# PSUM bank assignment and the PE waits around the fifth input projection and the output tiles of the even and odd mixers

A Trainium2 kernel in raw Bass, reviewed for correctness before it was run.

## The reference

~~~python
import math
import jax, jax.numpy as jnp
from jax import lax
import numpy as np
D_MODEL = 1024
BATCH = 1
SEQ = 128
DEPTH = 2
DEC_BATCH = 1
DEC_SEQ = 256
PAST_LEN = 128
GRID_W = 64
N_EVEN = (DEPTH + 1) // 2
N_ODD = DEPTH // 2
D_A = D_MODEL // 2
D_B = D_MODEL - D_A
A_HEADS = 4
A_DK = D_A // A_HEADS
A_DV = D_A // A_HEADS
B_HEADS = 8
B_DH = D_B // B_HEADS
NA_ROWS = 8
NA_COLS = 16
CHUNK = 32
Q_BLOCK = 128
CONV_W = 3
D_FF = ((8 * D_MODEL // 3 + 127) // 128) * 128
N_MOD = 9
AB_IN = 5 * D_A + 3 * D_B
EPS = 1e-6
LB_MAX = 1.0 - 1e-4
kernel_name = "hybrid_hgrn2_natten_shortconv_diffusion_step"
def rmsnorm(x, g):
    xf = x.astype(jnp.float32)
    y = xf * lax.rsqrt(jnp.mean(xf * xf, axis=-1, keepdims=True) + EPS)
    return (y * g.astype(jnp.float32)).astype(x.dtype)
def adaln(cond, w, b):
    return (jax.nn.silu(cond) @ w + b)[:, None, :]
def mod_chunk(mod, i):
    return mod[..., i * D_MODEL:(i + 1) * D_MODEL]
def pre_norm(x, mod, j, g):
    return rmsnorm(x, g) * (1 + mod_chunk(mod, 3 * j + 1)) + mod_chunk(mod, 3 * j)
def post_residual(x, out, mod, j, g, w):
    return x + w * mod_chunk(mod, 3 * j + 2) * rmsnorm(out, g)
def swiglu(h, w_in, w_out):
    gate, up = jnp.split(h @ w_in, 2, axis=-1)
    return (jax.nn.silu(gate) * up) @ w_out
def hgrn2_lower_bounds(a_lb):
    p = jax.nn.softmax(a_lb.astype(jnp.float32), axis=0)
    return jnp.clip(jnp.cumsum(p, axis=0) - p[0], 0.0, LB_MAX)
def hgrn2_forget(z, lb):
    f = lb + (1.0 - lb) * jax.nn.sigmoid(z)
    log_f = jnp.maximum(jnp.log1p(-lb) + jax.nn.log_sigmoid(z), jnp.log(jnp.maximum(f, 1e-30)))
    k = (1.0 - lb) * jax.nn.sigmoid(-z)
    return log_f, k
def chunk_scan(q, k, v, log_f, s0):
    Bn, L, H, _ = q.shape
    n = L // CHUNK
    def chunks(t):
        return t.reshape(Bn, n, CHUNK, H, t.shape[-1]).transpose(1, 0, 3, 2, 4)
    causal = jnp.tril(jnp.ones((CHUNK, CHUNK), dtype=bool))[:, :, None]
    def step(S, blk):
        qc, kc, vc, gc = blk
        b = jnp.cumsum(gc, axis=2)
        diff = jnp.where(causal, b[:, :, :, None, :] - b[:, :, None, :, :], -jnp.inf)
        decay = jnp.exp(diff)
        att = jnp.einsum('bhtk,bhsk,bhtsk->bhts', qc, kc, decay)
        o = jnp.einsum('bhts,bhsv->bhtv', att, vc) + jnp.einsum('bhtk,bhkv->bhtv', qc * jnp.exp(b), S)
        b_end = b[:, :, -1:, :]
        S = (jnp.exp(b_end[:, :, 0, :])[..., None] * S
             + jnp.einsum('bhsk,bhsv->bhkv', kc * jnp.exp(b_end - b), vc))
        return S, o
    S, o = lax.scan(step, s0, (chunks(q), chunks(k), chunks(v), chunks(log_f)))
    return o.transpose(1, 0, 3, 2, 4).reshape(Bn, L, H, -1), S
def hgrn2_mixer(a_q, a_ffw, a_fbw, a_i, a_g, lb, gnorm, s0):
    Bn, L, _ = a_q.shape
    def heads(t):
        return t.astype(jnp.float32).reshape(Bn, L, A_HEADS, -1)
    q, v = heads(a_q), heads(a_i)
    logf_f, k_f = hgrn2_forget(heads(a_ffw), lb[0].reshape(A_HEADS, A_DK))
    logf_b, k_b = hgrn2_forget(heads(a_fbw), lb[1].reshape(A_HEADS, A_DK))
    o_f, s_f = chunk_scan(q, k_f, v, logf_f, s0[:, 0])
    def flip(t):
        return jnp.flip(t, axis=1)
    o_b, s_b = chunk_scan(flip(q), flip(k_b), flip(v), flip(logf_b), s0[:, 1])
    o = rmsnorm(o_f + flip(o_b), gnorm).reshape(Bn, L, D_A)
    o = o * jax.nn.silu(a_g.astype(jnp.float32))
    return o.astype(a_q.dtype), jnp.stack([s_f, s_b], axis=1)
def na_heads(t):
    Bn, L, _ = t.shape
    return t.reshape(Bn, L, B_HEADS, B_DH).transpose(0, 2, 1, 3)
def context_attention(q, k, v):
    Bn, H, L, dh = q.shape
    nb = L // Q_BLOCK
    scale = 1.0 / math.sqrt(dh)
    qb = q.reshape(Bn, H, nb, Q_BLOCK, dh).transpose(2, 0, 1, 3, 4)
    def blk(qi):
        s = jnp.einsum('bhqd,bhkd->bhqk', qi, k).astype(jnp.float32) * scale
        p = jax.nn.softmax(s, axis=-1).astype(v.dtype)
        return jnp.einsum('bhqk,bhkd->bhqd', p, v)
    o = lax.map(blk, qb)
    return o.transpose(1, 2, 0, 3, 4).reshape(Bn, H, L, dh)
def neighbourhood_attention(q, k, v, ck, cv, rpb):
    Bn, H, L, dh = q.shape
    rows = L // GRID_W
    wr = min(NA_ROWS, rows)
    scale = 1.0 / math.sqrt(dh)
    r = jnp.arange(rows)
    key_rows = jnp.clip(r - wr // 2, 0, rows - wr)[:, None] + jnp.arange(wr)[None, :]
    col = jnp.arange(GRID_W)
    c0 = jnp.clip(col - NA_COLS // 2, 0, GRID_W - NA_COLS)
    col_ok = (col[None, :] >= c0[:, None]) & (col[None, :] < c0[:, None] + NA_COLS)
    qg = q.reshape(Bn, H, rows, GRID_W, dh)
    kg = k.reshape(Bn, H, rows, GRID_W, dh)[:, :, key_rows]
    vg = v.reshape(Bn, H, rows, GRID_W, dh)[:, :, key_rows]
    s_loc = jnp.einsum('bhrqd,bhrjkd->bhrqjk', qg, kg).astype(jnp.float32) * scale
    r_idx = (key_rows - r[:, None] + NA_ROWS - 1)[:, None, :, None]
    c_idx = jnp.clip(col[None, :] - col[:, None], -(NA_COLS - 1), NA_COLS - 1) + NA_COLS - 1
    bias = rpb.astype(jnp.float32)[:, r_idx, c_idx[None, :, None, :]]
    s_loc = jnp.where(col_ok[:, None, :], s_loc + bias[None], -jnp.inf)
    s_loc = s_loc.reshape(Bn, H, rows, GRID_W, wr * GRID_W)
    s_ctx = jnp.einsum('bhrqd,bhcd->bhrqc', qg, ck).astype(jnp.float32) * scale
    p = jax.nn.softmax(jnp.concatenate([s_loc, s_ctx], axis=-1), axis=-1)
    p_loc = p[..., :wr * GRID_W].reshape(Bn, H, rows, GRID_W, wr, GRID_W).astype(v.dtype)
    p_ctx = p[..., wr * GRID_W:].astype(v.dtype)
    o = (jnp.einsum('bhrqjk,bhrjkd->bhrqd', p_loc, vg)
         + jnp.einsum('bhrqc,bhcd->bhrqd', p_ctx, cv))
    return o.reshape(Bn, H, L, dh)
def split_even(p):
    idx = [D_A, 2 * D_A, 3 * D_A, 4 * D_A, 5 * D_A, 5 * D_A + D_B, 5 * D_A + 2 * D_B]
    return jnp.split(p, idx, axis=-1)
def even_mixer_context(h, w_in, w_out, lb, gnorm):
    Bn, L, _ = h.shape
    a_q, a_ff, a_fb, a_i, a_g, b_q, b_k, b_v = split_even(h @ w_in)
    s0 = jnp.zeros((Bn, 2, A_HEADS, A_DK, A_DV), jnp.float32)
    o_a, s_fin = hgrn2_mixer(a_q, a_ff, a_fb, a_i, a_g, lb, gnorm, s0)
    q, k, v = na_heads(b_q), na_heads(b_k), na_heads(b_v)
    o_b = context_attention(q, k, v).transpose(0, 2, 1, 3).reshape(Bn, L, D_B)
    out = jnp.concatenate([o_a, o_b], axis=-1) @ w_out
    return out, s_fin, k, v
def even_mixer_latent(h, w_in, w_out, lb, gnorm, rpb, s_ctx, k_ctx, v_ctx):
    Bn, L, _ = h.shape
    a_q, a_ff, a_fb, a_i, a_g, b_q, b_k, b_v = split_even(h @ w_in)
    o_a, _ = hgrn2_mixer(a_q, a_ff, a_fb, a_i, a_g, lb, gnorm, s_ctx.astype(jnp.float32))
    o_b = neighbourhood_attention(na_heads(b_q), na_heads(b_k), na_heads(b_v), k_ctx, v_ctx, rpb)
    o_b = o_b.transpose(0, 2, 1, 3).reshape(Bn, L, D_B)
    return jnp.concatenate([o_a, o_b], axis=-1) @ w_out
def conv_mixer(h, w_in, conv_w, w_out):
    L = h.shape[1]
    b_gate, c_gate, xin = jnp.split(h @ w_in, 3, axis=-1)
    u = jnp.pad(c_gate * xin, ((0, 0), (CONV_W // 2, CONV_W // 2), (0, 0)))
    y = sum(conv_w[j] * u[:, j:j + L] for j in range(CONV_W))
    return (b_gate * y) @ w_out
def setup_inputs(seed: int = 0) -> dict:
    key = jax.random.key(seed)
    ks = jax.random.split(key, 24)
    D = D_MODEL
    def nrm(k, shape, s):
        return jax.random.normal(k, shape, jnp.float32) * s
    return {
        'x_prompt': nrm(ks[0], (BATCH, SEQ, D), 1.0),
        'x_sample': nrm(ks[1], (DEC_BATCH, DEC_SEQ, D), 1.0),
        'c': nrm(ks[2], (DEC_BATCH, D), 1.0),
        'state_hgrn': nrm(ks[3], (DEC_BATCH, N_EVEN, 2, A_HEADS, A_DK, A_DV), 0.5),
        'cache_k': nrm(ks[4], (DEC_BATCH, N_EVEN, B_HEADS, PAST_LEN, B_DH), 1.0),
        'cache_v': nrm(ks[5], (DEC_BATCH, N_EVEN, B_HEADS, PAST_LEN, B_DH), 1.0),
        'c_ctx': nrm(ks[6], (D,), 1.0),
        'mod_w': nrm(ks[7], (DEPTH, D, N_MOD * D), D ** -0.5),
        'mod_b': nrm(ks[8], (DEPTH, N_MOD * D), 0.02),
        'norm_pre': 1.0 + nrm(ks[9], (DEPTH, 3, D), 0.02),
        'norm_post': 1.0 + nrm(ks[10], (DEPTH, 3, D), 0.02),
        'ffn_w_in': nrm(ks[11], (DEPTH, 2, D, 2 * D_FF), D ** -0.5),
        'ffn_w_out': nrm(ks[12], (DEPTH, 2, D_FF, D), D_FF ** -0.5),
        'ab_w_in': nrm(ks[13], (N_EVEN, D, AB_IN), D ** -0.5),
        'ab_w_out': nrm(ks[14], (N_EVEN, D_A + D_B, D), (D_A + D_B) ** -0.5),
        'a_lb': nrm(ks[15], (N_EVEN, 2, D_A), 1.0),
        'a_gnorm': 1.0 + nrm(ks[16], (N_EVEN, A_DV), 0.02),
        'b_rpb': nrm(ks[17], (N_EVEN, B_HEADS, 2 * NA_ROWS - 1, 2 * NA_COLS - 1), 0.1),
        'cv_w_in': nrm(ks[18], (N_ODD, D, 3 * D), D ** -0.5),
        'cv_conv': nrm(ks[19], (N_ODD, CONV_W, D), CONV_W ** -0.5),
        'cv_w_out': nrm(ks[20], (N_ODD, D, D), D ** -0.5),
    }
def reference(x_prompt, x_sample, c, state_hgrn, cache_k, cache_v, c_ctx, mod_w, mod_b,
              norm_pre, norm_post, ffn_w_in, ffn_w_out, ab_w_in, ab_w_out, a_lb, a_gnorm,
              b_rpb, cv_w_in, cv_conv, cv_w_out):
    lb_all = hgrn2_lower_bounds(a_lb)
    xp, xs = x_prompt, x_sample
    new_s, new_k, new_v = [], [], []
    for l in range(DEPTH):
        mod_p = adaln(c_ctx[None, :], mod_w[l], mod_b[l])
        mod_s = adaln(c, mod_w[l], mod_b[l])
        xp = post_residual(xp, swiglu(pre_norm(xp, mod_p, 0, norm_pre[l, 0]), ffn_w_in[l, 0], ffn_w_out[l, 0]),
                           mod_p, 0, norm_post[l, 0], 0.5)
        xs = post_residual(xs, swiglu(pre_norm(xs, mod_s, 0, norm_pre[l, 0]), ffn_w_in[l, 0], ffn_w_out[l, 0]),
                           mod_s, 0, norm_post[l, 0], 0.5)
        hp = pre_norm(xp, mod_p, 1, norm_pre[l, 1])
        hs = pre_norm(xs, mod_s, 1, norm_pre[l, 1])
        j = l // 2
        if l % 2 == 0:
            op, s_fin, k_ctx, v_ctx = even_mixer_context(hp, ab_w_in[j], ab_w_out[j], lb_all[j], a_gnorm[j])
            new_s.append(s_fin)
            new_k.append(k_ctx)
            new_v.append(v_ctx)
            os_ = even_mixer_latent(hs, ab_w_in[j], ab_w_out[j], lb_all[j], a_gnorm[j], b_rpb[j],
                                    state_hgrn[:, j], cache_k[:, j], cache_v[:, j])
        else:
            op = conv_mixer(hp, cv_w_in[j], cv_conv[j], cv_w_out[j])
            os_ = conv_mixer(hs, cv_w_in[j], cv_conv[j], cv_w_out[j])
        xp = post_residual(xp, op, mod_p, 1, norm_post[l, 1], 1.0)
        xs = post_residual(xs, os_, mod_s, 1, norm_post[l, 1], 1.0)
        xp = post_residual(xp, swiglu(pre_norm(xp, mod_p, 2, norm_pre[l, 2]), ffn_w_in[l, 1], ffn_w_out[l, 1]),
                           mod_p, 2, norm_post[l, 2], 0.5)
        xs = post_residual(xs, swiglu(pre_norm(xs, mod_s, 2, norm_pre[l, 2]), ffn_w_in[l, 1], ffn_w_out[l, 1]),
                           mod_s, 2, norm_post[l, 2], 0.5)
    state_hgrn_new = jnp.stack(new_s, axis=1)
    cache_k_new = jnp.stack(new_k, axis=1)
    cache_v_new = jnp.stack(new_v, axis=1)
    return (xp, xs, state_hgrn_new, cache_k_new, cache_v_new)
_drawn_inputs = setup_inputs
def setup_inputs(seed=0):
    import zlib
    import numpy as np
    out = dict(_drawn_inputs(seed))
    spreads = {}
    factors = {'norm_post': 2.95, 'a_gnorm': 4.979, 'b_rpb': 5.025}
    for name, (base, spread) in spreads.items():
        noise = np.random.default_rng([zlib.crc32(name.encode()), seed]).standard_normal(out[name].shape)
        drawn = base * np.exp(spread * noise) if base else spread * noise
        out[name] = __import__('jax').numpy.asarray(drawn.astype(out[name].dtype))
    for name, factor in factors.items():
        out[name] = (out[name] * factor).astype(out[name].dtype)
    return out
~~~

## The kernel before

This version passed the check below.

Parts that the change does not touch are left out, as marked.

~~~python
from contextlib import ExitStack
import numpy as np
import concourse.bass as bass
from concourse import mybir
P = 128
D_MODEL, SEQ, DEC_SEQ, DEPTH = 1024, 128, 256, 2
NT = SEQ + DEC_SEQ
GROUPS = ((0, SEQ), (SEQ, NT))
KD = D_MODEL // P
D_FF = 2816
KF = D_FF // P
D_A = D_MODEL // 2
HEADS_A, HEADS_B, DH = 4, 8, 64
AB_IN = 8 * D_A
GRID_W, NA_COLS, NA_ROWS, ROWS = 64, 16, 8, DEC_SEQ // 64
RPB_W, RPB_H = 2 * NA_COLS - 1, 2 * NA_ROWS - 1
TOKS = NT // P
UNITS = HEADS_A * TOKS
EPS = 1e-6
LB_MAX = 1.0 - 1e-4
LEVELS = 7
INNER = 5
BLK = 32
SIGMOIDS = (16,)
PADDED = NT + 3
RING = 6
SUM_COLS = 16
NEG = -1e30
# ... lines 29 to 31 left out
ALU = mybir.AluOpType
ACT = mybir.ActivationFunctionType
AX = mybir.AxisListType
PAR_MOD, PAR_PRE, PAR_POST, PAR_CONV, PAR_LB, PAR_GN, PAR_COND = 0, 144, 192, 240, 264, 272, 273
PAR_ROWS = 289
SUBLAYERS = (("ffn", 0), ("even", 0), ("ffn", 1), ("ffn", 2), ("odd", 0), ("ffn", 3))
HALF = (0.5, 1.0, 0.5, 0.5, 1.0, 0.5)
BETWEEN = ("modB", "modD", "modE", "modH", "modJ")
MOD_GROUPS = {"mod0": 2, "modA": 4, "modB": 1, "modC": 1, "modD": 1, "modF": 3, "modE": 1, "modG": 3, "modH": 1,
              "modJ": 1}
SUMMED = {0: "modA", 2: "modF", 3: "modG"}
SUMMED_OUT = (0, 1, 3, 4, 6, 7)
SUMMED_IN = 10
FOLD_IN = {10: 0, 18: 1}
FOLD_OUT = {3: 2, 9: 3}
# ... lines 47 to 57 left out
OPEN_BANK = (7, 6, 4, 7)
MOD_BANK = {6: 6, 7: 5, 8: 6, 12: 6, 16: 6, 17: 6}
IN_SLOTS = {"ffn": 22, "even": 16, "odd": 12}
OUT_SLOTS = {"ffn": 12, "even": 4, "odd": 4}
# ... lines 62 to 99 left out
LAST_THREE = 9
# ... lines 101 to 127 left out
def trunk(nc, x_prompt, x_sample, c, state_hgrn, cache_k, cache_v, c_ctx, mod_w, mod_b, norm_pre, norm_post,
# ... lines 129 to 133 left out
    with ctx:
        def sb(name, shape, dt=F32):
            return ctx.enter_context(nc.sbuf_tensor(name, shape, dt))
        def sem(name):
            return ctx.enter_context(nc.semaphore(name))
        X = sb("X", [P, KD, NT])
        RAW = sb("RAW", [P, RING, 8, 256])
        WH = sb("WH", [P, 4, 8, P], F32R)
        WL = sb("WL", [P, 4, 8, P], F32R)
        TT = sb("TT", [P, 4, NT])
        SQ = sb("SQ", [P, 2, NT])
        with nc.sbuf_tensor("BELOW_KPL", [P, 512], F32):
            with nc.sbuf_tensor("KPL", [P, 4, P], F32R) as KPL:
                pass
        SUMS = sb("SUMS", [P, 3 * NT])
        ACC, ROOT, RSTD = (SUMS[:, i * NT:(i + 1) * NT] for i in range(3))
        IDENT = sb("IDENT", [P, P])
        ONES = sb("ONES", [P, P])
        LMASK = sb("LMASK", [P, LEVELS * P], I32)[:, 0:INNER * BLK].rearrange("p (l t) -> p l t", l=INNER)
        WINDOW = sb("WINDOW", [P, GRID_W])
        PAR = sb("PAR", [P, NT])
        COND = sb("COND", [P, KD, 32])
        ROWS = sb("ROWS", [P, 256])
        RED = ROWS[:, :].rearrange("p (q n) -> p q n", q=16)
        MOD = sb("MOD", [P, 144, 2])
        CA = sb("CA", [P, 6, KD, 2])
        CC = sb("CC", [P, 6, KD, 2])
        LBT = sb("LBT", [P, 4, 8])
        SMALL = sb("SMALL", [P, 3, 4])
        STAT = sb("STAT", [P, 8, TOKS])
        EPSC = sb("EPSC", [P, 16])[:, 0:1]
        with nc.sbuf_tensor("OUTF", [P, KD, NT], F32) as OUTF:
            with nc.sbuf_tensor("PARTS", [P, 1024], F32) as PARTS:
                pass
        HH = sb("HH", [P, KD, NT], F32R)
        HL = sb("HL", [P, KD, NT], F32R)
        MIX_WORDS = 17152
        with nc.sbuf_tensor("AH", [P, KF, NT], F32R) as AH:
            with nc.sbuf_tensor("AL", [P, KF, NT], F32R) as AL:
                pass
        with ExitStack() as over_mix:
            def under(name, *shape):
                return over_mix.enter_context(nc.sbuf_tensor(name, [P, *shape], F32R))
            BQH, BKH = under("BQH", 4, NT), under("BKH", 4, NT)
            under("BELOW_KPH", 4 * NT + 384)
            KPH = under("KPH", 4, P)
            under("BELOW_BQL", 512 + 5 * 4 * NT)
            BQL, BKL = under("BQL", 4, NT), under("BKL", 4, NT)
        with ExitStack() as over_conv:
            over_conv.enter_context(nc.sbuf_tensor("BELOW_HC", [P, MIX_WORDS - 2 * KD * NT], F32R))
            HCH, HCL = (over_conv.enter_context(nc.sbuf_tensor(n, [P, KD, NT], F32R)) for n in ("HCH", "HCL"))
        MIX = sb("MIX", [P, MIX_WORDS])
        W7 = sb("W7", [P, 2, 2, SUM_COLS])
        FOLD = sb("FOLD", [P, 32])
# ... lines 188 to 197 left out
        BQ, BK, BV = mix(0, 4, NT), mix(W15, 4, NT), mix(2 * W15, TOKS, 512)
        BIAS = [mix(3 * W15, 6, GRID_W), mix(AT0_BIAS, 6, GRID_W)]
        CV = mix(3 * W15 + 896, HEADS_B, DH)
        KP = SUMS[:, 0:512].rearrange("p (a b) -> p a b", a=4)
        STRIP_W = 5 * RPB_W + GRID_W
        STRIP = [ROWS[:, 0:STRIP_W], TT[:, 3, 0:STRIP_W]]
        SQ_ODD = SUMS[:, 0:2 * NT].rearrange("p (a b) -> p a b", a=2)
        AT0 = 3 * W15 + 1408
        QF, KFW, FF, FB, KBW, V, G = (mix(AT0 + i * W15, 4, NT) for i in range(7))
        VT = mix(AT0 + 5 * W15, TOKS, 512)
        CKR = TT[:, :, :].rearrange("p a b -> p (a b)")[:, 0:512]
        QB = BK
        ATT = mix(2 * W15, UNITS, P)
        ATTD = mix(3 * W15, UNITS, BLK)
        ST = mix(3 * W15 + 384, 8, P)
        OUTM = mix(AT0 + 2 * W15, KD, NT)
        KS = G.rearrange("p h n -> p (h n)").rearrange("p (u t) -> p u t", u=UNITS)
        KJ = TT[:, :, :].rearrange("p a b -> p (a b)")
        KTOK = TT[:, :, :].rearrange("p a b -> p (a b)")[:, 0:1024].rearrange("p (h j t) -> p h j t", h=2, j=4)
        KOUT = SQ[:, :, :].rearrange("p a b -> p (a b)")[:, 0:512]
        CB, CG = mix(0, KD, PADDED), mix(KD * PADDED, KD, PADDED)
        U = mix(2 * KD * PADDED, 2, PADDED)
        Y = mix((2 * KD + 2) * PADDED, PADDED)
        OUTC = mix((2 * KD + 3) * PADDED + 1, KD, NT)
        XS = mix(0, TOKS, D_MODEL)
        XSQ = mix(TOKS * D_MODEL, TOKS, D_MODEL)
        PS = TT[:, 0:1, :].rearrange("p a (t n) -> p (a t) n", t=3)
        bank = [ctx.enter_context(nc.psum_tensor(f"bank{i}", [P, 512], F32)) for i in range(8)]
# ... lines 226 to 313 left out
        AB_ORDER = [10, 11, 12, 13, 14, 15, 2, 3, 4, 5, 0, 1, 6, 7, 8, 9]
        def used(st, n, b):
            return 4 + 2 * stages[st]["m"] + half_of(st, n, b) + 1
        HURRIED = ("in0", "in1", "in2", "in3", "in4", "out4", "in5")
# ... lines 318 to 367 left out
        def pe_half(e, st, jj, xh, xl, nk, out, first, last, i=0, steps=None):
            H = 2 * stages[st]["m"] + jj
# ... lines 370 to 382 left out
        def pe_four(e, st, outs, order, high_ready, ready, tail, high, low):
            H = 2 * stages[st]["m"]
            kh = [(H + b) % 4 for b in range(4)]
            for kk in order[:len(order) - tail]:
# ... lines 387 to 397 left out
                for b in range(4):
                    e.matmul(outs[b], WH[:, kh[b], kk, :], low(kk), start=False, stop=False)
                yield
            for kk in order[len(order) - tail:]:
                high_ready(kk)
                ready(kk)
            for b in range(4):
                for kk in order[len(order) - tail:]:
                    last = kk == order[-1]
                    e.matmul(outs[b], WH[:, kh[b], kk, :], high(kk), start=False, stop=False)
                    e.matmul(outs[b], WH[:, kh[b], kk, :], low(kk), start=False, stop=False)
                    mm = e.matmul(outs[b], WL[:, kh[b], kk, :], high(kk), start=False, stop=last)
                mm.then_inc(half_used, 1)
            yield
        def cols3(t):
            return t[:, 0:NT]
        def rows_of(n):
# ... lines 415 to 418 left out
        def h_home(s, d):
            return TT[:, d % 2 if s == 0 else d // 7, :] if s == 0 or d % 2 == 0 or d == 7 else cols3(bank[7])
        def sum_out(B, k):
            return B[:, 0:6 * SUM_COLS].rearrange("p (t k n) -> p t k n", t=TOKS, k=2)[:, :, k, 0]
        def partial(s, q):
            t = SUMS if q < SUMMED_IN else PARTS
            return t[:, 512 * (q % 2):512 * (q % 2) + 512].rearrange("p (c n) -> p c n", c=2)
        def fold_bank(k):
            return bank[7 if k < 2 else k]
        def folds_before(s):
            return summed_before(s) // 4
        hh = lambda kk: HH[:, kk, :]
        hl = lambda kk: HL[:, kk, :]
        def ab_bank(tau):
            return bank[tau % 4 if tau < 12 else tau % 2 if tau < 24 else 4 + tau % 4]
        def head_block(u):
            r = u % 6
            return 2 * (u // 6) + r % 2, r // 2
        def score_bank(u):
            return bank[(4, 2, 5, 3)[u % 4]]
        def weights_of(u):
            h, i = head_block(u)
            return (SQ, SQ_ODD)[h % 2][:, (i + 1) % 2, :]
        def attention_proj(step):
            part = 4 * (step % 2)
            if any(step in (at, at + 1) for at in SIGMOIDS):
                return 12 + step // 2 + step % 2, range(KD)
            if any(step in (at + 2, at + 3) for at in SIGMOIDS):
                return None
            return 12 + step // 2, range(part, part + 4)
        def two_halves(t, other, at, blocks, b, left=0, right=None):
            a, z = t.rearrange("p h n -> p (h n)"), other.rearrange("p h n -> p (h n)")
            step = z.offset - a.offset + (b if right is None else right) - left
            return bass.AP(tensor=a.tensor, offset=a.offset + at + left, ap=[a.ap[0], [2 * b, blocks], [step, 2], [1, b]])
        def level_bank(lv):
# ... lines 454 to 543 left out
        def _(act):
# ... lines 545 to 573 left out
            def mod_rows_out(g):
                B = bank[MOD_BANK[g]]
# ... lines 576 to 578 left out
            def mod_cols_out(g):
                B = bank[MOD_BANK[g]]
# ... lines 581 to 604 left out
            def high_parts(s):
                if s:
                    act.wait_ge(coef_ready, 3 * s + 2)
                for d in range(KD):
# ... lines 609 to 616 left out
                    act.wait_ge(h_scaled, 8 * s + d + 1)
                    for g, (t0, t1) in enumerate(GROUPS):
                        a = act.activation(HH[:, d, t0:t1], h_source(s, d)[:, t0:t1], ACT.Identity,
                                           bias=MOD[:, 24 * s + d, g:g + 1], scale=CA[:, s, d, g:g + 1])
                    a.then_inc(h_hi, 1)
                    if s and d in range(1, 7):
                        act.wait_ge(h_ready, 8 * s + d - 1)
                        for g, (t0, t1) in enumerate(GROUPS):
                            a = act.activation(TT[:, 2 + d % 2, t0:t1], h_source(s, d)[:, t0:t1], ACT.Identity,
                                               bias=MOD[:, 24 * s + d, g:g + 1], scale=CA[:, s, d, g:g + 1])
                        a.then_inc(h_full, 1)
                    if SUBLAYERS[s][0] == "ffn" and d == (0 if s else 7):
                        act.activation(STAT[:, 7, 0:1], EPSC[:], ACT.Silu)
            def tile_squares(s, st, n, b, d):
                act.wait_ge(half_used, used(st, n, b))
                B = bank[4 + d % 4]
                o2, y2 = (ACC[:], RSTD[:]) if d == 0 else (SQ[:, d % 2, :], TT[:, 2 + d % 2, :])
                if d == 0 and s in SUMMED:
                    act.wait_ge(mod_reduced, summed_before(s) + SUMMED_IN)
                if d >= 3:
                    act.wait_ge(sq_added, 6 * s + d - 2)
                act.activation(o2, cols3(B), ACT.Square).then_inc(out_sq, 1)
                if d == 0:
                    act.wait_ge(coef_ready, 3 * s + 3)
                if s == 5 or d == 7:
                    return
                if d >= 3:
                    act.wait_ge(y_added, 6 * s + d - 2)
                for g, (t0, t1) in enumerate(GROUPS):
                    a = act.activation(y2[:, t0:t1], B[:, t0:t1], ACT.Square, scale=CC[:, s, d, g:g + 1])
                a.then_inc(out_sqy, 1)
            def tile_scaled(s, OUT, d):
                for g, (t0, t1) in enumerate(GROUPS):
                    a = act.activation(OUT[:, d, t0:t1], bank[4 + d % 4][:, t0:t1], ACT.Copy,
                                       scale=CC[:, s, d, g:g + 1])
                a.then_inc(out_done, 1)
            def out_tile(s, OUT, st, n, b, d):
                tile_squares(s, st, n, b, d)
                tile_scaled(s, OUT, d)
            def x_rows_out(n):
                act.wait_ge(x_rows, n + 1)
                act.activation(rows_of(n), bank[1 + n % 3][:], ACT.Copy).then_inc(x_copied, 1)
            def turnover(s, OUT, n):
                st = f"out{s}"
                nxt = ahead(act, split_act, s, "out", n)
                if s not in SUMMED:
                    out_tile(s, OUT, st, n, 0, 6)
                nxt[0]()
                tile_squares(s, st, n, 1, 7)
                if s == 5:
                    nxt[1]()
                    x_rows_out(0)
                    x_rows_out(1)
                    tile_scaled(s, OUT, 7)
                    root(sum_out(bank[0], 0), 0, (stat_done, 2 * s + 1))
                    for at in range(2, 2 * TOKS):
# ... lines 673 to 677 left out
                act.wait_ge(xy_done, 8 * s + 8)
                tile_scaled(s, OUT, 7)
                high_parts(s + 1)
            def ffn(s):
                f, st = SUBLAYERS[s][1], f"in{s}"
                def pair(i, j):
# ... lines 684 to 686 left out
                    for b in range(2):
                        nxt[0][b]()
                        act.wait_ge(half_used, i * 12 + used(st, j, b))
                        act.wait_ge(gated, i * 6 + (base + b + 1))
                        act.activation(TT[:, b, :], cols3(bank[b]), ACT.Silu).then_inc(silu_done, 1)
                    nxt[1][0]()
                    nxt[1][1]()
# ... lines 694 to 716 left out
            def even(s):
                def proj(tau):
# ... lines 719 to 723 left out
                    if part in (3, 7):
# ... lines 725 to 728 left out
                        act.activation(dst[:, 0:2, :], ab_bank(tau - 1)[:].rearrange("p (t n) -> p t n", t=2),
                                       ACT.Copy).then_inc(proj_out, 1)
                        act.activation(dst[:, 2, :], ab_bank(tau)[:, 0:256], ACT.Copy).then_inc(proj_out, 1)
                        halves_ahead[0]()
                        halves_ahead[1]()
                        return
                    B = ab_bank(tau)
                    if part == 4:
                        act.wait_ge(half_used, used(f"in{s}", tau // 2, tau % 2))
                        act.wait_ge(diag_mm, 3)
                        act.activation(G[:, q, :], cols3(B), ACT.Silu).then_inc(proj_out, 1)
                        halves_ahead[tau % 2]()
                        return
# ... lines 742 to 747 left out
                    if part == 6:
# ... lines 749 to 751 left out
                        return
                    act.activation({0: QF, 1: FF, 2: FB}[part][:, q, :], cols3(B), ACT.Copy).then_inc(proj_out, 1)
                def gate_sigmoids(w):
                    z, k = (FF, FB)[w], (KFW, KBW)[w]
# ... lines 756 to 819 left out
                for lv in range(LEVELS):
# ... lines 821 to 825 left out
                    if lv == 6:
                        act.wait_ge(v_stored, 16)
                        B = level_bank(5)[:, 0:UNITS * BLK].rearrange("p (u t) -> p u t", u=UNITS)
# ... lines 829 to 833 left out
                for c in range(2):
                    B = bank[c][:, 0:384].rearrange("p (u t) -> p u t", t=64)
# ... lines 836 to 852 left out
                for h in range(HEADS_A):
                    act.wait_ge(o_mm, h + 1)
                    if h >= 2:
                        act.wait_ge(o_stat, h - 1)
                    act.activation(SQ[:, h % 2, :], cols3(bank[h]), ACT.Square).then_inc(o_sq, 1)
                    act.activation(FF[:, h, :], cols3(bank[h]), ACT.Copy).then_inc(o_copied, 1)
                    if h >= 1:
                        head_root(h - 1)
# ... lines 861 to 870 left out
            def odd(s):
                def conv_hi(d):
                    act.wait_ge(conv_done, d + 1)
                    for g, (t0, t1) in enumerate(GROUPS):
                        a = act.activation(HCH[:, d, t0:t1], CG[:, d, t0 + 1 + g:t1 + 1 + g], ACT.Copy)
                    a.then_inc(cat_hi, 1)
                for tau in range(24):
                    if tau % 2 == 0:
                        halves = ahead(act, split_act, s, "in", tau // 2)
                        halves[0]()
                        if tau >= 18:
                            conv_hi(tau - 18)
                        halves[1]()
                    elif tau >= 19:
                        conv_hi(tau - 18)
                    d = tau % 8
                    if tau < 16:
                        act.wait_ge(half_used, used(f"in{s}", tau // 2, tau % 2))
                        dst = (CB if tau < 8 else CG)[:, d, :]
                        for g, (t0, t1) in enumerate(GROUPS):
                            a = act.activation(dst[:, t0 + 1 + g:t1 + 1 + g], bank[tau % 4][:, t0:t1], ACT.Copy)
                        a.then_inc(proj_out, 1)
                    if tau == 3:
                        mod_rows_out(between(s))
                    if tau == 4:
                        mod_cols_out(between(s))
                conv_hi(6)
                conv_hi(7)
                for n in range(3):
                    for b in range(2):
                        ahead(act, split_act, s, "out", n)[b]()
                        out_tile(s, OUTC, f"out{s}", n, b, 2 * n + b)
                turnover(s, OUTC, 3)
# ... lines 904 to 912 left out
        def _(dve):
            dve.sem_inc(gated, 2)
            dve.sem_inc(act_ready, 2)
            def x_tiles(d0, d1):
                for d in range(d0, d1):
                    dve.wait_ge(x_turned, d + 1)
                    dve.tensor_copy(X[:, d, :], cols3(bank[1 + d % 4])).then_inc(x_set, 1)
            x_tiles(0, 4)
            dve.wait_ge(tp_done, 1)
# ... lines 922 to 955 left out
            def mod_sums(s, q, steps):
# ... lines 957 to 972 left out
                if steps[-1] == KD - 1:
# ... lines 974 to 976 left out
                    dve.tensor_reduce(RED[:, q, :], a.rearrange("p g (b i) -> p (g b) i", i=32), AX.X, ALU.add,
                                      apply_transpose=True).then_inc(mod_reduced, 1)
            def one_over(at, n):
                dve.wait_ge(root_done, n)
                dve.reciprocal(STAT[:, at + 1, :], STAT[:, at, :]).then_inc(rstd_done, 1)
            def scaled(s, d):
                if s and d == 1:
                    dve.wait_ge(out_done, 4 + 8 * s)
                if d >= 2:
                    dve.wait_ge(h_hi, 8 * s + d - 1)
                    dve.wait_ge(h_full, 8 * s + d - 1)
                dve.tensor_tensor(h_home(s, d), X[:, d, :], cols3(bank[5]), ALU.mult).then_inc(h_scaled, 1)
            def full(s, d):
                dve.wait_ge(h_scaled, 8 * s + d + 1)
# ... lines 991 to 995 left out
                x.then_inc(h_full, 1)
            def low(s, d):
                dve.wait_ge(h_full, 8 * s + d + 1)
                dve.wait_ge(h_hi, 8 * s + d + 1)
                dve.tensor_tensor(HL[:, d, :], TT[:, 2 + d % 2, :], HH[:, d, :].bitcast(F32),
                                  ALU.subtract).then_inc(h_ready, 1)
            def add_terms(s, d, OUT):
                if d == 0 and s == 5:
                    return
                if d == 0:
                    if s in SUMMED:
                        dve.wait_ge(mod_reduced, summed_before(s) + SUMMED_IN)
                    dve.wait_ge(out_done, 4 + 8 * s + 1)
                    dve.tensor_tensor(ROOT[:], X[:, 0, :], OUT[:, 0, :], ALU.mult).then_inc(xy_done, 1)
                    dve.wait_ge(coef_ready, 3 * s + 3)
                    last = CC[:, s, 7, :].rearrange("p (g n) -> p g n", n=1).broadcast_to([P, 2, SUM_COLS])
# ... lines 1012 to 1020 left out
                dve.tensor_tensor(RSTD[:], RSTD[:], TT[:, 2 + d % 2, :], ALU.add).then_inc(y_added, 1)
                dve.wait_ge(out_done, 4 + 8 * s + d + 1)
                dve.wait_ge(xy_added, 6 * s + d - 1)
                dve.tensor_tensor(TT[:, 0, :], X[:, d, :], OUT[:, d, :], ALU.mult).then_inc(xy_done, 1)
                dve.wait_ge(xy_done, 8 * s + d + 1)
                dve.tensor_tensor(ROOT[:], ROOT[:], TT[:, 0, :], ALU.add).then_inc(xy_added, 1)
            def scaled_y(OUT, d):
                return OUT[:, d, :] if d else cols3(bank[3])
            def scale_y(s, OUT, d):
                dve.wait_ge(row_bcast, 2 * s + 2)
                dve.wait_ge(out_done, 4 + 8 * s + d + 1)
                dve.tensor_tensor(scaled_y(OUT, d), OUT[:, d, :], cols3(bank[4]), ALU.mult).then_inc(y_scaled, 1)
            def add_y(OUT, d, n):
                dve.wait_ge(y_scaled, n)
                dve.tensor_tensor(X[:, d, :], X[:, d, :], scaled_y(OUT, d), ALU.add).then_inc(x_new, 1)
            def turnover(s, OUT, n):
                if s not in SUMMED:
                    add_terms(s, 6, OUT)
                else:
                    split_dve(dve, f"in{s + 1}", 1, 8)[0]()
                if s < 5:
                    dve.wait_ge(out_sq, 8 * s + 8)
                    dve.tensor_tensor(TT[:, 1, :], X[:, 7, :], cols3(bank[7]), ALU.mult).then_inc(xy_done, 1)
                    if s not in SUMMED:
                        split_dve(dve, f"in{s + 1}", 1, 8)[0]()
# ... lines 1046 to 1129 left out
                            add_terms(s, 2 * (n // 3) + b, OUTF)
                turnover(s, OUTF, 11)
            def even(s):
                def proj(tau):
                    halves_ahead = ahead(dve, split_dve, s, "in", tau // 2)
                    if AB_ORDER[tau // 2] // 2 not in (3, 7):
                        halves_ahead[tau % 2]()
                    elif tau % 2:
                        halves_ahead[0]()
                        halves_ahead[1]()
                def proj_low(tau):
                    part, q = divmod(AB_ORDER[tau // 2] * 2 + tau % 2, 4)
                    B = bank[tau % 4]
                    dve.wait_ge(proj_out, tau + 1)
                    if part == 5:
                        dve.tensor_tensor(BQL[:, q, 0:SEQ], B[:, 0:SEQ], BQH[:, q, 0:SEQ].bitcast(F32), ALU.subtract)
                        dve.tensor_tensor(in_rows(BQL[:, q, :]), mirrored(B), in_rows(BQH[:, q, :].bitcast(F32)),
                                          ALU.subtract).then_inc(proj_lo, 1)
                    else:
                        dve.tensor_tensor(KPL[:, q, :], B[:, 0:SEQ], KPH[:, q, :].bitcast(F32), ALU.subtract)
                        dve.tensor_tensor(BKL[:, q, 0:DEC_SEQ], B[:, SEQ:NT], BKH[:, q, 0:DEC_SEQ].bitcast(F32),
                                          ALU.subtract).then_inc(proj_lo, 1)
                ticks = [0]
                def tick(x):
                    x.then_inc(prep, 1)
# ... lines 1155 to 1176 left out
                for step in range(24 + 1):
                    u = step
                    if u < 24:
# ... lines 1180 to 1189 left out
                        dve.tensor_reduce(top, score_bank(u)[:, 0:NT if i else P], AX.X,
                                          ALU.max, negate=True).then_inc(s_max, 1)
                        dve.wait_ge(s_max, 2 * u + 1)
                        dve.tensor_scalar(top, top, DH ** -0.5, None, ALU.mult).then_inc(s_max, 1)
# ... lines 1194 to 1265 left out
                for h in range(HEADS_A):
                    dve.wait_ge(st_mm, h + 1)
                    B = bank[(4, 7)[h % 2]]
# ... lines 1269 to 1288 left out
                def head_scale(h):
                    dve.wait_ge(o_gated, h + 1)
                    dve.wait_ge(o_bcast, h + 1)
                    dve.tensor_tensor(FF[:, h, :], FF[:, h, :], cols3(bank[h]), ALU.mult).then_inc(o_step, 1)
                head_gate(0)
                for h in range(1, HEADS_A):
# ... lines 1295 to 1392 left out
        def _(pe):
# ... lines 1394 to 1458 left out
            def open_turn(n):
                pick = IDENT[:].rearrange("p (q r) -> p q r", r=32)[:, :, 0:2]
                pe.wait_ge(open_rows, n + 1)
                pe.matmul(bank[OPEN_BANK[n]][:, 0:8].rearrange("p (q g) -> p q g", g=2),
                          ROWS[:, n % 2 * P:n % 2 * P + P], pick, start=True, stop=True).then_inc(open_turned, 1)
            def mod_turn(g):
                pick = IDENT[:].rearrange("p (q r) -> p q r", r=32)[:, :, 0:2]
                B = bank[MOD_BANK[g]]
# ... lines 1467 to 1473 left out
            def fold(s, k):
                B = fold_bank(k)
                if k == 0:
                    pe.wait_ge(out_done, 4 + 8 * s)
                    if s == 0:
                        pe.wait_ge(open_cols, 4)
# ... lines 1480 to 1501 left out
            def first_four(s):
                steps = pe_four(pe, f"in{s}", [cols3(bank[b]) for b in range(4)], range(KD),
                                lambda kk: pe.wait_ge(h_hi, 8 * s + kk + 1),
                                lambda kk: pe.wait_ge(h_ready, 8 * s + kk + 1), 1, hh, hl)
                next(steps)
                if s == 0:
# ... lines 1508 to 1531 left out
            def last_turnover(s):
# ... lines 1533 to 1539 left out
                pe.wait_ge(out_sq, 8 * s + 8)
                sums(bank[0], SQ[:, 1, :], ones, at, closes=True).then_inc(stat_done, 1)
                pe.wait_ge(out_done, 4 + 8 * s + 7)
                for n in range(TOKS):
                    turned(OUTF, n, 4, out_rows)
                for n in range(TOKS, 2 * TOKS):
                    pe.wait_ge(x_copied, n - 2)
                    turned(X, n, 1, x_rows)
                    if n == TOKS:
                        pe.wait_ge(out_done, 4 + 8 * s + 8)
                    pe.wait_ge(y_ready, n - 2)
                    turned(OUTF, n, 4, out_rows)
            def turnover(s):
# ... lines 1553 to 1556 left out
                if s not in SUMMED:
                    early_sums(s)
                pe.wait_ge(out_done, 4 + 8 * s + 7)
                mod_four(st, range(1))
                pe.wait_ge(out_sq, 8 * s + 8)
                sums(bank[0], SQ[:, 1, :], lambda t: W7[:, group(t), :, :].rearrange("p k n -> p (k n)"),
                     lambda t: slice(2 * t * SUM_COLS, 2 * (t + 1) * SUM_COLS), closes=True).then_inc(stat_done, 1)
                mod_four(st, range(1, 2))
                pe.wait_ge(xy_done, 8 * s + 8)
                sums(bank[1], TT[:, 1, :], lambda t: CC[:, s, 7, group(t):group(t) + 1].broadcast_to([P, SUM_COLS]),
                     lambda t: sum_at(t, 0), closes=True).then_inc(stat_done, 1)
                mod_four(st, range(2, 3))
                pe.wait_ge(rstd_done, 2 * s + 2)
# ... lines 1570 to 1574 left out
            def ffn(s):
                f, st = SUBLAYERS[s][1], f"in{s}"
                def pair(i, j):
# ... lines 1578 to 1583 left out
                    for b in range(2):
                        pe.wait_ge(silu_done, i * 6 + (base + b + 1))
                        pe_half(pe, st, 2 * j + b, hh, hl, 8, cols3(bank[b]), True, True, i)
                    for b in range(2):
                        pe.wait_ge(gated, i * 6 + (base + b + 1))
                        pe_half(pe, st, 2 * j + 2 + b, hh, hl, 8, cols3(bank[2 + b]), True, True, i)
                        if b == 0 and j in FOLD_IN and s in SUMMED:
                            fold(s, FOLD_IN[j])
# ... lines 1592 to 1595 left out
                def half(i, h):
                    j, b = slot_of(st, h)
                    r, t = j % 3, (2 * (j // 3) + b) % 4
                    if r == 0:
                        pe.wait_ge(out_done, i * 4 + (8 * s + 2 * (j // 3) + b + 1))
                    if b == 0:
                        pe.wait_ge(act_ready, 2 + 22 * f + min(8 * r + 8, KF))
                    if j == 3 and b == 1 and s in SUMMED:
                        pe.wait_ge(mod_cols, first_group(SUMMED[s]) + 2)
                    if h == 23 and s in SUMMED:
                        early_sums(s)
                    pe_half(pe, st, h, lambda kk: AH[:, 8 * r + kk, :], lambda kk: AL[:, 8 * r + kk, :], out_nk(st, j),
                            cols3(bank[4 + t]), r == 0, r == 2, i)
                    if b == 0 and s in SUMMED and j in FOLD_OUT and 4 * FOLD_OUT[j] < summed_slots(s):
                        fold(s, FOLD_OUT[j])
                if s in SUMMED:
                    for h in range(24):
                        half(0, h)
                    pe.wait_ge(mod_cols, between(s + 1))
                else:
                    with pe.Fori(0, 2) as i:
                        for h in range(12):
                            half(i, h)
                turnover(s)
            def out_four(s, order, at, tail, high, low):
                pe.wait_ge(out_done, 8 * s + 4)
                return pe_four(pe, f"out{s}", [cols3(bank[4 + b]) for b in range(4)], order,
                               lambda kk: pe.wait_ge(cat_hi, at(kk)), lambda kk: pe.wait_ge(cat_ready, at(kk)), tail, high, low)
            def out_small(s, high, low):
                for n in range(2, 4):
                    for b in range(2):
                        d = 2 * n + b
                        pe.wait_ge(out_done, 8 * s + d + 1)
                        pe_half(pe, f"out{s}", d, high, low, 8, cols3(bank[4 + d % 4]), True, True)
            def even(s):
                def proj(tau, steps=None):
                    if steps and steps[0]:
                        pe_half(pe, f"in{s}", tau, hh, hl, 8, cols3(ab_bank(tau)), True, True, steps=steps)
                        return
                    if tau in (24, 25):
                        pe.wait_ge(s_exp, tau - 1)
                    elif tau == 26:
                        pe.wait_ge(p_copied, 24)
                    elif tau == 27:
                        pe.wait_ge(ob_done, 4)
                    else:
                        pe.wait_ge(proj_out, tau - 1 if tau in range(14, 24) else tau - 3)
                    if tau in range(4, 12):
                        pe.wait_ge(proj_lo, tau - 3)
                    part = AB_ORDER[tau // 2] // 2
                    if part not in (3, 7):
                        pe_half(pe, f"in{s}", tau, hh, hl, 8, cols3(ab_bank(tau)), True, True, steps=steps)
                        return
                    j = tau // 2
                    H = 2 * (stages[f"in{s}"]["m"] + j)
                    k = H % 4
                    pe.wait_ge(half_ready, H + 2)
                    for t in ((0, 1), (2,))[tau % 2]:
                        out = ab_bank(tau)[:, (t % 2) * 256:(t % 2) * 256 + 256].rearrange("p (b n) -> p b n", b=2)
                        tok = slice(t * P, (t + 1) * P)
                        for kk in range(KD):
# ... lines 1657 to 1699 left out
                def values(u):
                    h, i = 2 * (u // 6), head_block(u)[1]
                    if i == 0:
                        for b in range(2):
                            pe.matmul(bank[7][DH * b:DH * b + DH, 0:P], BV[:, 0, (h + b) * DH:(h + b + 1) * DH],
                                      weights_of(u - 1 + b)[:, 0:P], start=True, stop=True).then_inc(pv_done, 1)
                        return
                    for t in range(3):
# ... lines 1708 to 1829 left out
                for h in range(HEADS_A):
# ... lines 1831 to 1838 left out
                    if h >= 1:
                        head_stat(h - 1)
                steps = out_four(s, (4, 5, 6, 7, 0, 1, 2, 3), lambda kk: kk - 4 + 1 if kk >= 4 else 4 + kk + 1, 4, hh, hl)
                next(steps)
                head_stat(HEADS_A - 1)
                head_spread(0)
                head_spread(1)
                next(steps)
                head_spread(2)
                head_spread(3)
                for _ in steps:
                    pass
                out_small(s, hh, hl)
                turnover(s)
            def odd(s):
                first_four(s)
                for tau in range(4, 24):
                    if tau >= 20:
                        pe.wait_ge(conv_step, 4 * (tau - 20) + 1)
                    elif tau >= 4:
                        pe.wait_ge(proj_out, 32 + tau - 3)
                    pe_half(pe, f"in{s}", tau, hh, hl, 8, cols3(bank[tau % 4]), True, True)
                    if tau == 4:
                        mod_turn(between(s))
                for _ in out_four(s, range(KD), lambda kk: 8 + kk + 1, 1, lambda kk: HCH[:, kk, :], lambda kk: HCL[:, kk, :]):
                    pass
                out_small(s, lambda kk: HCH[:, kk, :], lambda kk: HCL[:, kk, :])
                turnover(s)
            pe.sem_inc(silu_done, 2)
            pe.sem_inc(out_done, 4)
            pe.wait_ge(cond_ready, 1)
            open_piece(0)
            pe.wait_ge(rstd_done, 1)
            spread(bank[5], 6)
# ... lines 1873 to 1876 left out
_INS = ['x_prompt', 'x_sample', 'c', 'state_hgrn', 'cache_k', 'cache_v', 'c_ctx', 'mod_w', 'mod_b', 'norm_pre',
        'norm_post', 'ffn_w_in', 'ffn_w_out', 'ab_w_in', 'ab_w_out', 'a_lb', 'a_gnorm', 'b_rpb', 'cv_w_in',
        'cv_conv', 'cv_w_out']
_OUTS = [(1, 128, 1024), (1, 256, 1024), (1, 1, 2, 4, 128, 128), (1, 1, 8, 128, 64), (1, 1, 8, 128, 64)]
def kernel(**inputs):
# ... lines 1882 to 1887 left out
    for name, a in given.items():
        arrays[f"in_{name}"] = a
        args.append(nc.dram_tensor(f"in_{name}", a.shape, mybir.dt.from_np(a.dtype), kind="ExternalInput").ap())
    for i, shape in enumerate(_OUTS):
        args.append(nc.dram_tensor(f"out_{i}", shape, F32, kind="ExternalOutput").ap())
# ... lines 1893 to 1896 left out
~~~

## The change

The change lets TensorE run on without waiting for bank 0 to be drained after the first four input projections of the even and odd mixers. Projection 4 goes to the idle bank 4, so its `proj_out` and `proj_lo` waits are dropped. In the odd mixer, output tile 0 moves to bank 0. Tile 4 then finds bank 4 free and needs no wait for tile 0 to be evacuated.

~~~diff
--- before.py
+++ after.py
@@ -429,9 +429,15 @@
             return summed_before(s) // 4
         hh = lambda kk: HH[:, kk, :]
         hl = lambda kk: HL[:, kk, :]
         def ab_bank(tau):
+            if tau == 4:
+                return bank[4]
             return bank[tau % 4 if tau < 12 else tau % 2 if tau < 24 else 4 + tau % 4]
+        def conv_bank(tau):
+            return bank[4 if tau == 4 else tau % 4]
+        def out_bank(s, d):
+            return bank[0 if s == 4 and d == 0 else 4 + d % 4]
         def head_block(u):
             r = u % 6
             return 2 * (u // 6) + r % 2, r // 2
         def score_bank(u):
@@ -628,9 +634,9 @@
                     if SUBLAYERS[s][0] == "ffn" and d == (0 if s else 7):
                         act.activation(STAT[:, 7, 0:1], EPSC[:], ACT.Silu)
             def tile_squares(s, st, n, b, d):
                 act.wait_ge(half_used, used(st, n, b))
-                B = bank[4 + d % 4]
+                B = out_bank(s, d)
                 o2, y2 = (ACC[:], RSTD[:]) if d == 0 else (SQ[:, d % 2, :], TT[:, 2 + d % 2, :])
                 if d == 0 and s in SUMMED:
                     act.wait_ge(mod_reduced, summed_before(s) + SUMMED_IN)
                 if d >= 3:
@@ -646,9 +652,9 @@
                     a = act.activation(y2[:, t0:t1], B[:, t0:t1], ACT.Square, scale=CC[:, s, d, g:g + 1])
                 a.then_inc(out_sqy, 1)
             def tile_scaled(s, OUT, d):
                 for g, (t0, t1) in enumerate(GROUPS):
-                    a = act.activation(OUT[:, d, t0:t1], bank[4 + d % 4][:, t0:t1], ACT.Copy,
+                    a = act.activation(OUT[:, d, t0:t1], out_bank(s, d)[:, t0:t1], ACT.Copy,
                                        scale=CC[:, s, d, g:g + 1])
                 a.then_inc(out_done, 1)
             def out_tile(s, OUT, st, n, b, d):
                 tile_squares(s, st, n, b, d)
@@ -887,9 +893,9 @@
                     if tau < 16:
                         act.wait_ge(half_used, used(f"in{s}", tau // 2, tau % 2))
                         dst = (CB if tau < 8 else CG)[:, d, :]
                         for g, (t0, t1) in enumerate(GROUPS):
-                            a = act.activation(dst[:, t0 + 1 + g:t1 + 1 + g], bank[tau % 4][:, t0:t1], ACT.Copy)
+                            a = act.activation(dst[:, t0 + 1 + g:t1 + 1 + g], conv_bank(tau)[:, t0:t1], ACT.Copy)
                         a.then_inc(proj_out, 1)
                     if tau == 3:
                         mod_rows_out(between(s))
                     if tau == 4:
@@ -1138,9 +1144,9 @@
                         halves_ahead[0]()
                         halves_ahead[1]()
                 def proj_low(tau):
                     part, q = divmod(AB_ORDER[tau // 2] * 2 + tau % 2, 4)
-                    B = bank[tau % 4]
+                    B = ab_bank(tau)
                     dve.wait_ge(proj_out, tau + 1)
                     if part == 5:
                         dve.tensor_tensor(BQL[:, q, 0:SEQ], B[:, 0:SEQ], BQH[:, q, 0:SEQ].bitcast(F32), ALU.subtract)
                         dve.tensor_tensor(in_rows(BQL[:, q, :]), mirrored(B), in_rows(BQH[:, q, :].bitcast(F32)),
@@ -1618,16 +1624,17 @@
                             half(i, h)
                 turnover(s)
             def out_four(s, order, at, tail, high, low):
                 pe.wait_ge(out_done, 8 * s + 4)
-                return pe_four(pe, f"out{s}", [cols3(bank[4 + b]) for b in range(4)], order,
+                return pe_four(pe, f"out{s}", [cols3(out_bank(s, b)) for b in range(4)], order,
                                lambda kk: pe.wait_ge(cat_hi, at(kk)), lambda kk: pe.wait_ge(cat_ready, at(kk)), tail, high, low)
             def out_small(s, high, low):
                 for n in range(2, 4):
                     for b in range(2):
                         d = 2 * n + b
-                        pe.wait_ge(out_done, 8 * s + d + 1)
-                        pe_half(pe, f"out{s}", d, high, low, 8, cols3(bank[4 + d % 4]), True, True)
+                        if out_bank(s, d - 4) is out_bank(s, d):
+                            pe.wait_ge(out_done, 8 * s + d + 1)
+                        pe_half(pe, f"out{s}", d, high, low, 8, cols3(out_bank(s, d)), True, True)
             def even(s):
                 def proj(tau, steps=None):
                     if steps and steps[0]:
                         pe_half(pe, f"in{s}", tau, hh, hl, 8, cols3(ab_bank(tau)), True, True, steps=steps)
@@ -1637,11 +1644,11 @@
                     elif tau == 26:
                         pe.wait_ge(p_copied, 24)
                     elif tau == 27:
                         pe.wait_ge(ob_done, 4)
-                    else:
+                    elif tau != 4:
                         pe.wait_ge(proj_out, tau - 1 if tau in range(14, 24) else tau - 3)
-                    if tau in range(4, 12):
+                    if tau in range(5, 12):
                         pe.wait_ge(proj_lo, tau - 3)
                     part = AB_ORDER[tau // 2] // 2
                     if part not in (3, 7):
                         pe_half(pe, f"in{s}", tau, hh, hl, 8, cols3(ab_bank(tau)), True, True, steps=steps)
@@ -1854,11 +1861,11 @@
                 first_four(s)
                 for tau in range(4, 24):
                     if tau >= 20:
                         pe.wait_ge(conv_step, 4 * (tau - 20) + 1)
-                    elif tau >= 4:
+                    elif tau >= 5:
                         pe.wait_ge(proj_out, 32 + tau - 3)
-                    pe_half(pe, f"in{s}", tau, hh, hl, 8, cols3(bank[tau % 4]), True, True)
+                    pe_half(pe, f"in{s}", tau, hh, hl, 8, cols3(conv_bank(tau)), True, True)
                     if tau == 4:
                         mod_turn(between(s))
                 for _ in out_four(s, range(KD), lambda kk: 8 + kk + 1, 1, lambda kk: HCH[:, kk, :], lambda kk: HCL[:, kk, :]):
                     pass
~~~

## The check

The check is the build for the chip, then a run in the instruction-level simulator with its race detector on. The run must end, and the outputs must be finite and agree with the reference within bounds. The ways it can end:

A. it passes
B. a data race: two accesses to the same memory (SBUF, PSUM or DRAM) that nothing orders, a PSUM bank conflict among them
C. a semaphore race: a wait that different increments can meet, or an increment or clear that is not ordered with a wait and can change what the wait sees
D. deadlock or hang: instructions wait on each other for ever, whether the build finds the cycle, the simulator stops, or the run times out
E. NaN or inf turns up in an output or on the way
F. wrong values: finite, but they differ from the reference by more than the check allows
G. a read of memory that was never written or still holds another tile's data, or an access out of bounds
H. the build refuses the kernel: no space, an operand or instruction that the hardware rules do not allow, or a check of the builder such as low-precision accumulation
I. the chip stops the program with an error

## The review, before the run

**Even mixer, projection 4 in bank 4.** The previous reader of bank 4 is `scale_y` on VectorE, which multiplies by `cols3(bank[4])` in the turnover before. Projection 4 follows `first_four`, whose tail waits for `h_ready` at `8 * s + 8`. VectorE makes that increment after `scale_y`, `add_y`, `scaled` and `low` of the last tile, so this reuse is ordered.

The readers follow the move. ACT takes `B = ab_bank(tau)`, and `proj_low` now does too. Projection 5 still waits for `proj_out` 2 and `proj_lo` 2. Projection 8 returns to bank 0 after `proj_out` 5 and `proj_lo` 5, which cover projections 0 and 4. `score_bank(0)` is bank 4, but the scores need the keys and come after that point. `MOD_BANK` names only banks 5 and 6. The bank used for transposing the cached keys is not shown, which leaves a small doubt.

**Odd mixer, projection 4.** The same argument holds through `h_ready`. ACT reads `conv_bank(tau)`. Projection 5 waits for `proj_out` 34, and projection 8 waits for 37, which covers projection 4.

**Odd mixer, tile 4 in bank 4.** Its last user is projection 4, drained before projection 8. `out_bank(4, 0) is out_bank(4, 4)` is false, so only this wait is dropped. Tiles 5 to 7 keep theirs; tile 5 waits for `out_done` 38, which covers tiles 0 and 1. The later sums in bank 0 therefore follow ACT's reads of tile 0. `tile_squares` and `tile_scaled` both use `out_bank`.

**Odd mixer, tile 0 in bank 0: the least trusted place.** Bank 0 was last written by projection 20, which holds the conv input for d = 4. VectorE reads it directly: ACT copies only `tau < 16`. The wait `conv_step, 4 * (tau - 20) + 1` shows that the first of four steps per d frees the bank.
- Bank 0 is therefore free at `conv_step` 17.
- The last such wait on PE is at projection 23, for `4 * 3 + 1 = 13`. That proves the read for d = 3 only.
- `out_four` then waits for `out_done` at `8 * 4 + 4 = 36`. The preset 4 plus 32 earlier tiles already meet it.
- The first k step waits for `cat_hi` 9, which means conv d = 0. ACT issues `conv_hi(0)` at `tau` 18.
- The first matmul has `start` set and writes bank 0. No visible wait orders it after VectorE's read for d = 4.

One indirect edge could save it: the wait for the weight halves inside `pe_four`, in omitted lines.
- If PE waits for all four halves first, the fourth is split by ACT after `conv_hi(4)`. That needs `conv_done` 5, and the read is ordered.
- If each b waits for its own half, b = 0 needs only the first output half. ACT splits it at `tau` 20, before `conv_hi(2)`. VectorE's share is also due around `tau` 20, perhaps before conv d = 4.
- No wait stands before the k loop, and ACT's odd loop does its `halves[0]` before its own work. Both suggest that the edge is missing.

In time, VectorE has probably read the bank while projection 23 runs, so finite wrong values are less likely than a report from the race detector. The Trainium skill page "PSUM — Partial Sum Buffer" says that a TensorE write and a VectorE read on the same bank and quadrant must be kept apart by a semaphore.

**Other checks.** The change only removes waits, so it adds no deadlock. Semaphore increments and totals are unchanged. Shapes, dtypes and SBUF layout are untouched. Each moved tile is 384 fp32 columns and fits one bank. Every bank read follows a matmul with `start` set.

Chances: A 0.41, B 0.50, C 0.02, D 0.02, E 0.01, F 0.02, G 0.01, H 0.005, I 0.005.

Forecast: B

## The result

The version failed with a data race.

~~~text
PsumBankConflict: PSUM bank conflict (core 0): PE WRITE(bank0) and the earlier DVE READ(bank0) both use PSUM bank 0, partitions 0-31, and nothing orders them: the earlier instruction is DVE instruction #1744 and engine PE is only synchronized with DVE instructions through #1736. Two engines may not access one 2048-byte PSUM bank within the same 32-partition quadrant at the same time, reads included and whether or not their bytes overlap (here partitions 0-127 on DVE and 0-127 on PE): the bank is one single-ported RAM per partition and the hardware does not arbitrate. On trn2 the NEFF runs to completion and NRT reports TRAINIUM_NC_ERROR_TYPE_PSUM_COLLISION (NRT_EXEC_COMPLETED_WITH_ERR, code 1004), a colliding read can return corrupted data and a colliding Activation or DVE write is mostly dropped; measured for every pairing of a PE write, an Activation read or write and a DVE read or write in one block, clean across quadrants and across banks. Order the two with a semaphore wait, or put them on different banks. (neuron-cc's scheduler fences such pairs, in a pass concourse does not run; Tile serializes the accesses to each PSUM bank.)
Prior Instruction I-6943 : DVE TensorTensor out=[dt.float32@MIX_set+6322:[[17152, 128], [1, 256]]] in=[dt.float32@bank0_set+128:[[512, 128], [1, 256]], dt.float32@MIX_set+4774:[[17152, 128], [1, 256]]] op=AluOpType.mult  update:S[conv_step]++1
Current Instruction I-16129 :  PE Matmult wait:S[half_hi]>=269 out=[dt.float32@bank0_set:[[512, 128], [1, 384]]] in=[dt.float32r@HCH_set:[[3072, 128], [1, 384]], dt.float32r@WH_set:[[4096, 128], [1, 128]]] start_tensor_calc=True stop_tensor_calc=False tile_size=(128, 128) tile_position=(0, 0) 
~~~

## The repair

A later version passed the same check. Against the failing version:

~~~diff
--- before.py
+++ after.py
@@ -1619,18 +1619,20 @@
                         half(0, h)
                     pe.wait_ge(mod_cols, between(s + 1))
                 else:
                     with pe.Fori(0, 2) as i:
                         for h in range(12):
                             half(i, h)
                 turnover(s)
             def out_four(s, order, at, tail, high, low):
                 pe.wait_ge(out_done, 8 * s + 4)
+                if s == 4:
+                    pe.wait_ge(conv_step, 4 * 4 + 1)
                 return pe_four(pe, f"out{s}", [cols3(out_bank(s, b)) for b in range(4)], order,
                                lambda kk: pe.wait_ge(cat_hi, at(kk)), lambda kk: pe.wait_ge(cat_ready, at(kk)), tail, high, low)
             def out_small(s, high, low):
                 for n in range(2, 4):
                     for b in range(2):
                         d = 2 * n + b
                         if out_bank(s, d - 4) is out_bank(s, d):
                             pe.wait_ge(out_done, 8 * s + d + 1)
                         pe_half(pe, f"out{s}", d, high, low, 8, cols3(out_bank(s, d)), True, True)
~~~

## Why

**The fault.** `out_bank` sends output tile 0 of the odd mixer (`s == 4`) to bank 0. Before the change, `out_four` wrote banks 4 to 7, while the odd projections cycled through banks 0 to 3, so tile 0 shared no bank with the odd projections. Now its first matmul must follow the last reader of bank 0, and no wait orders that.

**The last reader.** Projection 20 writes bank 0 (`tau % 4`), and it holds the conv input for d = 4. ACT copies only `tau < 16`, so VectorE reads this bank itself.

The tool's addresses name the same read:
- `CG` starts at 8 * 387 = 3096, and 4774 − 3096 = 1678 = 4 * 387 + 130, so one input is `CG` for d = 4 from column 130.
- `U` starts at 6192, and 6322 is its column 130.
- The other input is `bank0_set+128`, 256 wide, which is the latent group of projection 20.

This takes `mix` offsets as word offsets in `MIX`. Its definition is left out, but both numbers fit.

**What PE has waited for.**
- Projections 20 to 23 wait for `conv_step` 1, 5, 9 and 13. The last proves the bank read for d = 3 only. Bank 0 is released at `4 * 4 + 1` = 17.
- `out_done` 36 is the preset 4 plus 8 tiles for each of four earlier sublayers. It says nothing about this sublayer.
- The first k step asks for `cat_hi` 9, which stands for `conv_hi(0)` and so only for the conv of d = 0.

**The indirect edge.** The weight-half wait could have carried the order through ACT. The failing instruction shows `S[half_hi]>=269`. The earlier slots add up to 34 + 20 + 34 + 34 + 12 = 134, so H for `out4` is 268, and 269 means its first half alone. PE therefore did not wait for all four halves.

The checker agrees: PE is ordered with VectorE through #1736, and the read is #1744. Which step #1736 belongs to cannot be told, because the number of VectorE instructions per d is not shown.

**The repair.** `if s == 4:` with `pe.wait_ge(conv_step, 4 * 4 + 1)` makes PE wait for 17 before it issues any matmul of `out_four`. The increment sits on the reading instruction itself, as the tool's `update:S[conv_step]++1` shows, so it follows the read. VectorE is in order, so the read of the first token group is covered too.

This cures the race; it does not merely silence the check. The wait is emitted when `out_four` is called, and the even mixer (`s` = 1) skips it.

The rest of the change stands as it was: projection 4 in bank 4 for both mixers, the dropped `proj_out` and `proj_lo` waits, `proj_low` reading `ab_bank(tau)`, and tile 4 without its `out_done` wait. The later version keeps all of it and passed, so none of it caused the failure.

**Not settled.** No run shows whether the matmul and the read would overlap in time, nor how much of the intended saving the new wait takes back.

## On a chip

Yes, if the two overlap: the skill page "PSUM — Partial Sum Buffer" says that a TensorE write beside a VectorE read in one bank and quadrant is not arbitrated, ends with status 1004 and can give the reader wrong data. By the code, a matmul with `start` set that came first would also replace the conv input before VectorE had read it. Whether the timing on a chip brings them together is not shown.

## The review in hindsight

The review was right on letter and place. The deciding step was to ask who last used bank 0 before tile 0. It found that VectorE reads projection 20 there directly, that the bank is free at `conv_step` 17, and that PE's last wait is 13. It also ruled out `out_done` 36 and `cat_hi` 9 with numbers.

It left one edge open, the weight-half wait in omitted lines of `pe_four`, and so gave A 0.41. The run settled that point the way the review leaned: the matmul waits for the first half only.

The remark that VectorE "has probably read the bank while projection 23 runs" rests on no timing. It was worded as a guess and did not change the letter. The small doubt over the bank for the cached keys is closed by the later passing run, which keeps that move.

## What to carry to other kernels

When a tile moves to another PSUM bank, find the last access of every engine to the new bank and the semaphore value that releases it, then compare that value with the largest one the writer has waited for. A wait that was enough for the old bank need not cover the new one. In a rotating set of banks, the last trip's release may be waited for by nobody, because no later trip reused that bank. An order inherited through another engine's semaphore counts only if the exact value waited for lies behind the read.
